# A change to a kernel

A Trainium2 kernel in raw Bass. Each change is traced through the code before it is run; then its result is given, and at the end why.

## The inputs

From the reference program:

~~~python
D_MODEL = 1024
BATCH = 1
SEQ = 256
DEPTH = 2
DEC_BATCH = 8
DEC_SEQ = 8
PAST_LEN = 256
PAGE_SIZE = 128
N_MIXERS = 2
N_ATTN_LAYERS = (DEPTH + 1) // 2
N_RET_LAYERS = DEPTH // 2
ATTN_HEADS = 16
ATTN_HEAD_DIM = 64
ATTN_WIDTH = ATTN_HEADS * ATTN_HEAD_DIM
IDX_HEADS = 8
IDX_DIM = 64
IDX_TOPK_MAX = 256
Q_BLOCK = 128
ROPE_THETA = 10000.0
ATTN_IN = 3 * ATTN_WIDTH + IDX_HEADS * IDX_DIM + IDX_DIM + IDX_HEADS
RET_HEADS = 4
RET_QK_DIM = D_MODEL // RET_HEADS
RET_V_DIM = 2 * D_MODEL // RET_HEADS
RET_CHUNK = 128
RET_IN = 2 * RET_HEADS * RET_QK_DIM + 2 * RET_HEADS * RET_V_DIM
N_EXPERTS = 16
N_GROUPS = 4
EXPERTS_PER_GROUP = N_EXPERTS // N_GROUPS
TOPK_EXPERTS = 2
EXPERT_DIM = D_MODEL // 2
DEEPNORM_ALPHA = (2 * DEPTH) ** 0.25
DEEPNORM_BETA = (8 * DEPTH) ** -0.25
LN_EPS = 1e-5
kernel_name = "hybrid_dsa_retention_moe_step"
F32 = jnp.float32
_drawn_inputs = setup_inputs
def setup_inputs(seed: int = 0) -> dict:
    key = jax.random.key(seed)
    ks = jax.random.split(key, 24)
    n_pages = PAST_LEN // PAGE_SIZE
    used = DEC_BATCH * n_pages
    pool = used + used // 4
    def nrm(k, shape, scale):
        return jax.random.normal(k, shape, F32) * scale
    return {
        'x_prompt': nrm(ks[0], (BATCH, SEQ, D_MODEL), 1.0),
        'x_sample': nrm(ks[1], (DEC_BATCH, DEC_SEQ, D_MODEL), 1.0),
        'cache_k': nrm(ks[2], (N_ATTN_LAYERS, pool, PAGE_SIZE, ATTN_HEADS, ATTN_HEAD_DIM), 1.0),
        'cache_v': nrm(ks[3], (N_ATTN_LAYERS, pool, PAGE_SIZE, ATTN_HEADS, ATTN_HEAD_DIM), 1.0),
        'cache_idx_k': nrm(ks[4], (N_ATTN_LAYERS, pool, PAGE_SIZE, IDX_DIM), 1.0),
        'state_ret': nrm(ks[5], (N_RET_LAYERS, DEC_BATCH, RET_HEADS, RET_QK_DIM, RET_V_DIM), 0.3),
        'page_table': jax.random.permutation(ks[6], pool)[:used].reshape(DEC_BATCH, n_pages).astype(jnp.int32),
        'w_in_attn': nrm(ks[7], (N_ATTN_LAYERS, D_MODEL, ATTN_IN), D_MODEL ** -0.5),
        'w_out_attn': nrm(ks[8], (N_ATTN_LAYERS, ATTN_WIDTH, D_MODEL), ATTN_WIDTH ** -0.5 * DEEPNORM_BETA),
        'w_in_ret': nrm(ks[9], (N_RET_LAYERS, D_MODEL, RET_IN), D_MODEL ** -0.5),
        'ret_norm_gain': 1.0 + nrm(ks[10], (N_RET_LAYERS, RET_HEADS * RET_V_DIM), 0.02),
        'w_out_ret': nrm(ks[11], (N_RET_LAYERS, RET_HEADS * RET_V_DIM, D_MODEL), (RET_HEADS * RET_V_DIM) ** -0.5 * DEEPNORM_BETA),
        'w_router': nrm(ks[12], (D_MODEL, N_EXPERTS), D_MODEL ** -0.5),
        'b_router': nrm(ks[13], (N_EXPERTS,), 0.01),
        'w_exp_gate': nrm(ks[14], (DEPTH, N_EXPERTS, D_MODEL, EXPERT_DIM), D_MODEL ** -0.5),
        'w_exp_up': nrm(ks[15], (DEPTH, N_EXPERTS, D_MODEL, EXPERT_DIM), D_MODEL ** -0.5),
        'w_exp_down': nrm(ks[16], (DEPTH, N_EXPERTS, EXPERT_DIM, D_MODEL), EXPERT_DIM ** -0.5 * DEEPNORM_BETA),
        'ln_gain': 1.0 + nrm(ks[17], (DEPTH, 2, D_MODEL), 0.02),
        'ln_bias': nrm(ks[18], (DEPTH, 2, D_MODEL), 0.02),
    }
def setup_inputs(seed=0):
    import zlib
    import numpy as np
    out = dict(_drawn_inputs(seed))
    spreads = {}
    factors = {'ret_norm_gain': 5.353}
    for name, (base, spread) in spreads.items():
        noise = np.random.default_rng([zlib.crc32(name.encode()), seed]).standard_normal(out[name].shape)
        drawn = base * np.exp(spread * noise) if base else spread * noise
        out[name] = __import__('jax').numpy.asarray(drawn.astype(out[name].dtype))
    for name, factor in factors.items():
        out[name] = (out[name] * factor).astype(out[name].dtype)
    return out
~~~

## The kernel

This version passes the check below. Parts that the changes do not touch are left out, as marked.

~~~python
from contextlib import ExitStack
import numpy as np
import concourse.bass as bass
from concourse import mybir
ALU = mybir.AluOpType
ACT = mybir.ActivationFunctionType
AX = mybir.AxisListType.X
F32 = mybir.dt.float32
F32R = mybir.dt.float32r
I32 = mybir.dt.int32
D = 1024
KC = D // 128
PROMPT, NSEQ, DSEQ = 256, 8, 8
SAMPLE = NSEQ * DSEQ
TOK = PROMPT + SAMPLE
ROWS = [128, 128, 64]
PAST, PAGE = 256, 128
HEADS, HD = 16, 64
# ... lines 19 to 21 left out
RH, RQ, RV = 4, 256, 512
# ... lines 23 to 30 left out
IN_ORDER = (6, 7, 0, 1, 2, 3, 4, 5)
# ... lines 32 to 37 left out
    place, before, high, high_before, held = {}, {}, {}, {}, {}
# ... lines 39 to 92 left out
def psum_uses():
    count, use = [0] * 8, {}
    def take(key, bank):
        use[key] = (bank, count[bank])
        count[bank] += 1
# ... lines 98 to 169 left out
        for t in range(3):
            take(("proj", 0, t, u), 2 * t + u)
    turn("x1")
    moe(0)
    turn("x2")
    for n in range(8):
        for t in range(3):
# ... lines 177 to 194 stand in the diff
            if n:
                take(("oturn", n - 1, t), 4 + (3 * n + t) % 2)
    for t in range(3):
        take(("oturn", 3, t), 4 + t % 2)
    for u in range(2):
        for t in range(3):
            take(("proj", 1, t, u), 2 * t + u)
# ... lines 202 to 204 left out
USE = psum_uses()
# ... lines 206 to 208 left out
RET_C = {"rrope": 3 * 2 * 128, "decay": RH * 256, "sdecay": RH * 64, "qdecay": 2 * RH * DSEQ,
         "kdecay": 2 * RH, "ksel": NSEQ * RH}
def constants():
# ... lines 212 to 239 left out
    lg = np.log(1.0 - 2.0 ** (-5.0 - np.arange(RH)))
# ... lines 241 to 243 left out
    c["decay"] = np.where(diff >= 0, np.exp(diff * lg[None, :, None]) * ks, 0).reshape(128, -1)
    sd = np.zeros((128, RH, 64))
# ... lines 246 to 257 left out
GAMMA8 = [float(np.exp(DSEQ * np.log(1.0 - 2.0 ** (-5.0 - h)))) for h in range(RH)]
def nth(key, p):
    if isinstance(p, int):
        return USE[key(p)]
    (b, n1), (_, n2) = USE[key(1)], USE[key(2)]
    assert all(USE[key(i)] == (b, n1 + (i - 1) * (n2 - n1)) for i in range(1, NE // 2 - 1))
# ... lines 264 to 277 left out
def build(nc, A, O):
    with ExitStack() as ctx:
        def sb(name, width, dt=F32, rows=128):
            return ctx.enter_context(nc.sbuf_tensor(name, [rows, width], dt))
        def sem(name):
            return ctx.enter_context(nc.semaphore(name))
# ... lines 284 to 298 left out
        epst = sb("epst", 1)
# ... lines 300 to 305 left out
        arena = sb_with_parts("arena", ARENA)
        bank = [ctx.enter_context(nc.psum_tensor(f"bank{b}", [128, 512], F32)) for b in range(8)]
# ... lines 308 to 372 left out
        RC = columns(part(sum(RET_C.values()), 0), RET_C)
# ... lines 374 to 376 left out
        kt = kt_flat.rearrange("p (t h d) -> p t h d", t=3, h=RH)
        rqT = part(KC * TOK).rearrange("p (c t) -> p c t", c=KC)
        rkT = part(KC * TOK).rearrange("p (c t) -> p c t", c=KC)
        roT = arena[:, at[0] - 2 * KC * TOK:at[0]].rearrange("p (c t) -> p c t", c=2 * KC)
        gain = part(RH * RV // 128)
        inn = part(384)
        rst = part(3 * 20).rearrange("p (t j) -> p t j", t=3)
# ... lines 384 to 386 left out
        st_out = part(1024).rearrange("p (b n) -> p b n", b=2)
# ... lines 388 to 419 left out
        sto_stored = [sem("sto_stored0"), sem("sto_stored1")]
        rvar, rstd, rnmr, o_ready = sem("rvar"), sem("rstd"), sem("rnmr"), sem("o_ready")
        qm_ready, kd_ready, go_ready = sem("qm_ready"), sem("kd_ready"), sem("go_ready")
        high_ready, low_ready, first_low_ready, x_high = (sem("high_ready"), sem("low_ready"), sem("first_low_ready"),
                                                          sem("x_high"))
        ro_high, ro_ready, rout_used = sem("ro_high"), sem("ro_ready"), sem("rout_used")
        half_ready, silu_ready = sem("half_ready"), sem("silu_ready")
        NIN = len(IN_ORDER)
        block = ctx.enter_context(nc.Block())
        NPAIR = NE // 2
        def wait_full(eng, *key):
            b, n = USE[key]
            eng.wait_ge(bank_full[b], n + 1)
            return bank[b]
        def wait_emptied(eng, *key):
            b, n = USE[key]
            eng.wait_ge(bank_free[b], n + 1)
        def freed(key):
            return bank_free[USE[key][0]]
# ... lines 439 to 478 left out
        def high_part(act, d):
            key = PARTED[d]
            wait_landed(act, key)
            wait_let_go(act, HIGH_BEFORE[key])
            for k in ([slice(0, 4), slice(4, 8)] if d == 0 else [slice(0, 8)]):
                act.activation(rounded(key)[:, k], weights(key)[:, k], ACT.Copy).then_inc(high_ready, 1)
# ... lines 485 to 554 left out
        def _(pool):
# ... lines 556 to 561 left out
            pool.memset(epst[:, :], EPS).then_inc(zeroed, 1)
# ... lines 563 to 574 left out
            for t in range(3):
                pool.wait_ge(r_ready, 3 + t + 1)
                pool.dma_start(token_rows(O["ik_p"], O["ik_s"], t), R[0:ROWS[t], t, 0:ID]).then_inc(tile_stored[t], 16)
            for d in (3, 4, 5):
                low_part(pool, d)
            for n in (4, 5):
# ... lines 581 to 583 left out
                for t in range(3):
                    pool.wait_ge(r_ready, 3 * n + t + 1)
                    pool.dma_start(token_rows(O["k_p"], O["k_s"], t)[:, (n - 4) * 512:(n - 3) * 512],
                                   R[0:ROWS[t], t, :]).then_inc(tile_stored[t], 16)
            for t in range(3):
                wait_emptied(pool, "in", 7, t)
                pool.dma_start(token_rows(O["v_p"], O["v_s"], t), V[0:ROWS[t], t, :]).then_inc(v_stored, 16)
            pool.wait_ge(relu_used, IH)
            wait_full(pool, "ikturn", NSEQ - 1)
            ln_load(0)
            pool.wait_ge(v_stored, 3 * 16)
            pool.wait_ge(x_ready, 3)
            ln_load(1)
            low_part(pool, NIN)
            pool.wait_ge(x_ready, 6)
            pool.dma_start(arena[:, 0:sum(RET_C.values())], A["c_ret"]).then_inc(ret_c_in, 16)
# ... lines 600 to 614 stand in the diff
                low_part(pool, NIN + n)
            pool.wait_ge(x_ready, 9)
            ln_load(3)
            for t in range(3):
                pool.wait_ge(x_ready, 9 + t + 1)
                pool.dma_start(token_rows(O["y_p"], O["y_s"], t), X[0:ROWS[t], t, :]).then_inc(y_stored, 16)
            for t in range(3):
                pool.wait_ge(tile_stored[t], 3 * 16)
            for b in range(2):
                pool.wait_ge(sto_stored[b], RH * 16)
# ... lines 625 to 629 left out
        def before_overflow(key, L):
            keys = list(USE)
            return keys.index(key) <= keys.index(("scatter", L, NPAIR - 1, 5))
        def experts_pe(pe, L, fill, full):
            def nfill(key, p):
                b, n = nth(key, p)
                pe.wait_ge(bank_free[b], n)
                return bank[b]
# ... lines 638 to 643 left out
            ps = fill(("counts", L))
# ... lines 645 to 647 left out
            ps = fill(("totals", L))
# ... lines 649 to 651 left out
            def gather(p, q):
# ... lines 653 to 655 left out
                for h in range(2):
                    ps = nfill(key(h), x) if not (q is None and p == 0) else fill(("gather", L, 0, h))
# ... lines 658 to 663 left out
            def scatter(q, key_p):
                for j in range(6):
# ... lines 666 to 669 left out
                    pe.matmul(bank[b][0:r, :], GT[:, t * 128:t * 128 + r], ys[:, h * 512:(h + 1) * 512],
# ... lines 671 to 768 left out
        def _(pe):
            def fill(key):
                b, n = USE[key]
                if n:
                    pe.wait_ge(bank_free[b], n)
                return bank[b]
            def full(key):
                return bank_full[USE[key][0]]
# ... lines 777 to 852 left out
            for n in range(8):
# ... lines 854 to 856 left out
                for t in range(3):
# ... lines 858 to 864 left out
                    project(fill(("in", n, t)), t, x_parts, parts(key), width_of(key), halfway=halfway).then_inc(full(("in", n, t)), 1)
# ... lines 866 to 935 left out
            for s in range(NSEQ + 1):
# ... lines 937 to 948 left out
                if 0 <= b < NSEQ:
                    pe.wait_ge(p_s, b + 1)
                    ps = fill(("pturn_s", b))
# ... lines 952 to 954 left out
                if s < NSEQ:
                    ps = fill(("sattn", s))
# ... lines 957 to 964 left out
                if 0 <= b < NSEQ:
                    raw = slot(PLACE["cache", b])
                    ps = fill(("pv_s", b))
# ... lines 968 to 980 left out
            for u in range(2):
                wait_landed(pe, ("out", u))
                for t in range(3):
# ... lines 984 to 987 left out
                    project(fill(("proj", 0, t, u)), t, lambda t, _, k: oT[:, k, t * 128:t * 128 + ROWS[t]], [weights(("out", u))]).then_inc(full(("proj", 0, t, u)), 1)
            turn("x1", 0, route(0))
            experts_pe(pe, 0, fill, full)
            turn("x2", 3)
            for n in range(8):
                pe.wait_ge(low_ready, NIN + n)
                for t in range(3):
# ... lines 995 to 997 left out
                    project(fill(("rin", n, t)), t, x_parts, parts(("rin", n))).then_inc(full(("rin", n, t)), 1)
                    if 0 < n <= 4:
                        i = n - 1
                        src = RR[:, (3 * i + t) % 2, :] if i < 2 else kt[:, t, 2 * (i - 2):2 * (i - 2) + 2].rearrange("p h d -> p (h d)")
                        pe.wait_ge(rk_ready, 3 * i + t + 1)
                        ps = fill(("rturn", i, t))
                        r = ROWS[t]
                        for c in range(4):
                            last = pe.transpose(ps[:, c * 128:c * 128 + r], src[0:r, c * 128:(c + 1) * 128], ident[0:r, 0:r])
                        last.then_inc(full(("rturn", i, t)), 1)
            for t in range(3):
                for n in range(4):
# ... lines 1010 to 1035 stand in the diff
                    last = pe.matmul(ps[0:64, h * 64:(h + 1) * 64], rkT[:, 2 * h + c, PROMPT:TOK], rqT[:, 2 * h + c, PROMPT:TOK],
                                     start=(c == 0), stop=(c == 1))
            last.then_inc(full(("sinner",)), 1)
            wait_emptied(pe, "sinner")
            pe.wait_ge(qm_ready, 1)
            so = [fill(("so", g)) for g in range(2)]
            for s in range(NSEQ):
                g = s // 4
                if s % 4 == 0:
                    for h in range(RH):
                        pe.matmul(so[g][32 * h:32 * h + 32, :], innS[0:64, h, 32 * g:32 * g + 32], v[0:64, 2, h, :], start=True, stop=False)
                wait_landed(pe, ("state", s))
                st = weights(("state", s))
                for c in range(2):
                    for h in range(RH):
                        last = pe.matmul(so[g][32 * h:32 * h + 32, :], QM[:, 2 * h + c, s, :], st[:, 2 * h + c, :],
                                         start=False, stop=(s % 4 == 3 and c == 1))
                if s % 4 == 3:
                    last.then_inc(full(("so", g)), 1)
                pe.wait_ge(kd_ready, s + 2)
                for j in range(8):
                    h, c = j // 2, j % 2
# ... lines 1058 to 1063 stand in the diff
                r = ROWS[t]
                for c in range(4):
                    last = pe.transpose(ps[:, c * 128:c * 128 + r], v[0:r, t, n, c * 128:(c + 1) * 128], ident[0:r, 0:r])
                last.then_inc(full(("oturn", n, t)), 1)
            for n in range(4):
                pe.wait_ge(low_ready, NIN + 8 + n)
                for t in range(3):
                    project(fill(("rin", 8 + n, t)), t, x_parts, parts(("rin", 8 + n))).then_inc(full(("rin", 8 + n, t)), 1)
                    if n:
# ... lines 1073 to 1083 stand in the diff
                    for t in range(3):
                        last = project(banks[t], t, gated, parts(("rout", 2 * u + kh)), start=(kh == 0), stop=(kh == 1))
                        if kh:
                            last.then_inc(full(("proj", 1, t, u)), 1)
                        elif t == 2:
                            last.then_inc(rout_used, 1)
            turn("x3", 6, route(1))
            experts_pe(pe, 1, fill, full)
        def norm_act(act, j):
            for t in range(3):
                act.wait_ge(var_ready, 3 * j + t + 1)
                r = ROWS[t]
                act.activation(sv[0:r, t, 0:1], mv[0:r, t, 1:2], ACT.Sqrt, bias=epst[0:r, 0:1]).then_inc(std_ready, 1)
        def experts_act(act, L):
            def nth_full(key, p):
                b, n = nth(key, p)
                act.wait_ge(bank_full[b], n + 1)
                return bank[b], bank_free[b]
            for t in range(3):
                act.wait_ge(x_ready, 6 * L + t + 1)
                act.activation(Y[0:ROWS[t], t, :], X[0:ROWS[t], t, :], ACT.Copy, scale=ALPHA).then_inc(y_begun, 1)
# ... lines 1105 to 1129 left out
            def over_body(n, b, e):
                moves = [(1, lambda: act.activation(xs[:, :, 0:64], bank[0][:, :].rearrange("p (c s) -> p c s", c=KC), ACT.Copy)),
                         (2, lambda: act.activation(sil[0:64, :], bank[2][0:64, :], ACT.Silu)),
                         (4, lambda: act.activation(hT[:, :, 0:64], bank[4][:, :].rearrange("p (m s) -> p m s", m=4)[:, :, 0:64], ACT.Copy)),
                         (5, lambda: act.activation(GT[0:64, :], bank[5][0:64, 0:TOK], ACT.Copy)),
                         (6, lambda: act.activation(ys[0:64, 0:512], bank[6][0:64, :], ACT.Copy)),
                         (7, lambda: act.activation(ys[0:64, 512:1024], bank[7][0:64, :], ACT.Copy))]
# ... lines 1137 to 1142 left out
        def _(act):
# ... lines 1144 to 1146 left out
            def turned(name):
                for t in range(3):
                    for h in range(2):
# ... lines 1150 to 1153 left out
                        copy(single(out) if parted else out, ps[:, :].rearrange("p (c t) -> p c t", c=4)[:, :, 0:r])\
                            .then_inc(x_high if parted else freed((name, t, h)), 1)
            def staged(key, t, out, func=ACT.Copy, width=512):
                ps = wait_full(act, *key)
                if t < 2:
                    act.activation(out[:, 0:width], ps[:, 0:width], func).then_inc(freed(key), 1)
# ... lines 1160 to 1164 left out
            def index_step(k):
# ... lines 1166 to 1169 left out
                if k < NSEQ:
                    ps = wait_full(act, "ikturn", k)
                    copy(kiS[0:64, k % 2, 0:PAST], ps[0:64, 0:PAST])
                    copy(kiS[64:128, k % 2, 0:PAST], ps[0:64, 0:PAST]).then_inc(freed(("ikturn", k)), 1)
                if 0 < k <= NSEQ:
                    s = k - 1
                    ps = wait_full(act, "sindex", s)
                    act.activation(reluS[0:64, s % 2, :], ps[0:64, 0:KEYS], ACT.Relu, scale=ID ** -0.5).then_inc(freed(("sindex", s)), 1)
# ... lines 1178 to 1183 left out
            for n in range(8):
# ... lines 1185 to 1188 left out
                for t in range(3):
# ... lines 1190 to 1196 left out
                    if 0 < n <= 6:
# ... lines 1198 to 1201 left out
                        if i == 1:
                            copy(kiT[:, t * 128:t * 128 + r], ps[:, 0:r]).then_inc(freed(("inturn", i, t)), 1)
                        else:
                            copy(dst[:, :, t * 128:t * 128 + r], view).then_inc(freed(("inturn", i, t)), 1)
                    if n >= 5:
                        index_step(k - 15)
                if n == 2:
                    ps = wait_full(act, "wturn")
                    copy(wiT[0:IH, :], ps[0:IH, 0:64]).then_inc(freed(("wturn",)), 1)
                if n == 3:
                    m = 0
                    for qt in range(2):
                        nk = 128 * (qt + 1)
                        for cc in range(2):
                            for par in range(2):
# ... lines 1217 to 1219 left out
                                act.activation(relu[:, m % 2, 0:2 * nk], ps[:, 0:2 * nk], ACT.Relu, scale=ID ** -0.5)\
                                   .then_inc(freed(("index", qt, cc, par)), 1)
                                m += 1
            index_step(NSEQ + 1)
            for n in range(16 + 2):
                m = n - 2
                if m >= 0:
                    w = 256 * (m // 8 + 1)
                    ps = wait_full(act, "pturn", m)
                    copy(PT[:, m % 2, 0:w], ps[:, 0:w]).then_inc(freed(("pturn", m)), 1)
                if n < 16:
# ... lines 1231 to 1233 left out
                    for j in range(2):
                        last = act.activation(P[:, n % 3, j * nk:(j + 1) * nk], P[:, n % 3, j * nk:(j + 1) * nk], ACT.Exp,
                                              bias=small[:, c + 2 + j:c + 3 + j], scale=HD ** -0.5, accum_out=small[:, c + 4 + j:c + 5 + j])
                    last.then_inc(exp_ready, 1)
                if m >= 0:
# ... lines 1239 to 1241 left out
                    copy(oT[o:o + 64, 2 * cc:2 * cc + 2, qt * 128:(qt + 1) * 128],
                         ps[o:o + 64, 0:256].rearrange("p (c t) -> p c t", c=2)).then_inc(freed(("pv", m)), 1)
            for s in range(NSEQ + 1):
                if s < NSEQ:
# ... lines 1246 to 1248 left out
                    for j in range(2):
                        ps = wait_full(act, "kturn", s, j)
                        copy(KT[:, 2 * j:2 * j + 2, 0:PAST], ps[:, :].rearrange("p (c k) -> p c k", c=2)).then_inc(freed(("kturn", s, j)), 1)
                if s:
# ... lines 1253 to 1255 left out
                    copy(PT[0:64, b % 2, 256:384], ps[0:64, 256:384]).then_inc(freed(("pturn_s", b)), 1)
                if s < NSEQ:
# ... lines 1258 to 1260 left out
                    act.activation(P[:, s % 2, 0:KEYS], ps[:, 0:KEYS], ACT.Exp, bias=small[:, c + 1:c + 2], scale=HD ** -0.5,
                                   accum_out=small[:, c + 2:c + 3]).then_inc(freed(("sattn", s)), 1)
# ... lines 1263 to 1265 left out
            high_part(act, NIN)
            norm_act(act, 1)
            turned("x2")
            for n in range(8):
                if n < 7:
                    high_part(act, NIN + n + 1)
                for t in range(3):
                    k = 3 * n + t
                    if n < 4:
                        if k >= 2:
                            act.wait_ge(re_used, k - 1)
                        staged(("rin", n, t), t, RE[:, k % 2, :])
                    else:
                        staged(("rin", n, t), t, v[:, t, n - 4, :])
                    if 0 < n <= 4:
                        i, r = n - 1, ROWS[t]
# ... lines 1282 to 1311 stand in the diff
                copy(single(high), rlow[n][:, :, cols]).then_inc(ro_high, 1)
            for n in range(4):
                high_part(act, NIN + 9 + n)
                for t in range(3):
                    k = 3 * n + t
                    if k >= 2:
# ... lines 1318 to 1321 left out
            high_part(act, NIN + 13)
            for t in range(3):
                round_gated(3, t)
            for n in (14, 15):
                high_part(act, NIN + n)
# ... lines 1327 to 1333 left out
        def experts_dve(dve, L, step):
            def nth_full(key, p):
                b, n = nth(key, p)
                dve.wait_ge(bank_full[b], n + 1)
                return bank[b], bank_free[b]
# ... lines 1339 to 1342 left out
            def first_max(values, weights_, width, out, tmp, top, mark):
                step(dve.tensor_reduce(top, values, AX, ALU.max))
                step(dve.tensor_tensor(tmp, values, over16(top, width), ALU.is_equal))
                step(dve.tensor_tensor(tmp, tmp, weights_.unsqueeze(1).to_broadcast([128, 3, width]), ALU.mult))
# ... lines 1347 to 1357 left out
            dve.tensor_copy(e3[0:64, 2, :], ps[0:64, 2 * NE:3 * NE]).then_inc(freed(("router", L)), 1)
# ... lines 1359 to 1363 left out
            step(dve.reciprocal(one[2], one[1]))
            step(dve.tensor_tensor(e3, e3, over16(one[2]), ALU.mult))
# ... lines 1366 to 1378 left out
            step(dve.tensor_scalar(four[7], four[5], 1.0, BIG, ALU.subtract, ALU.mult))
# ... lines 1380 to 1394 left out
            dve.tensor_tensor(chosen, chosen, over16(C["valid"]), ALU.mult).then_inc(chosen_ready, 1)
# ... lines 1396 to 1400 left out
            dve.scalar_tensor_tensor(out=place, in0=ps[:, 0:3 * NE].rearrange("p (t e) -> p t e", t=3), scalar=1.0, in1=chosen,
                                     op0=ALU.add, op1=ALU.mult).then_inc(freed(("counts", L)), 1)
# ... lines 1403 to 1426 left out
            def pair(p, first=False, final=False):
# ... lines 1428 to 1435 left out
                dve.tensor_tensor(hid, sil, ps[:, :], ALU.mult).then_inc(free, 1)
# ... lines 1437 to 1450 left out
            dve.tensor_reduce(one[7][:, 0:1], ps[:, 0:NE], AX, ALU.max).then_inc(freed(("totals", L)), 1)
# ... lines 1452 to 1463 left out
            def over_body(n, b, e):
# ... lines 1465 to 1475 left out
                dve.tensor_tensor(hid[0:64, :], sil[0:64, :], bank[3][0:64, :], ALU.mult).then_inc(S["dve"], 1)
                for j in range(6):
# ... lines 1478 to 1480 left out
                    dve.tensor_tensor(y, y, bank[OVER_BANK[j]][0:ROWS[t], :], ALU.add).then_inc(S["dve"], 1)
# ... lines 1482 to 1485 left out
        def _(dve):
            step = Chain(dve, dve_step)
            def rope(x, y, a, table, nh, d, r, used, ready):
# ... lines 1489 to 1494 left out
                dve.tensor_tensor(y[:, :, 1, :], x[:, :, 0, :], sin, ALU.mult).then_inc(used[0], 1)
# ... lines 1496 to 1504 left out
            def fold(count, key, out, width=512):
                dve.wait_ge(half_ready, count)
                ps, out = bank[USE[key][0]], out[0:64, 0:width]
                dve.tensor_tensor(out, out, ps[64:128, 0:width], ALU.add).then_inc(freed(key), 1)
# ... lines 1509 to 1539 left out
            def low_x(name, count):
                for t in range(3):
                    for h in range(2):
# ... lines 1543 to 1547 left out
                        dve.tensor_tensor(single(low), ps[:, :].rearrange("p (c t) -> p c t", c=4)[:, :, 0:r], single(high),
                                          ALU.subtract).then_inc(freed((name, t, h)), 1)
# ... lines 1550 to 1558 left out
            dve.tensor_tensor(WP[0:64], AC["wsel"][0:64].rearrange("p (s t) -> p s t", s=NSEQ),
                              ps[0:64, 0:64].unsqueeze(1).to_broadcast([64, NSEQ, 64]), ALU.mult).then_inc(freed(("wspread",)), 1)
# ... lines 1561 to 1611 left out
            dve.tensor_tensor(masked, ps[0:64, 0:KEYS], AC["scausal"][0:64, :], ALU.min).then_inc(freed(("sscore",)), 1)
            wait_emptied(dve, "sscore")
            sample_choice = choose(masked, 64, TOPK_S, AC["scausal"][0:64, :], masked)
            def scale(n):
# ... lines 1616 to 1620 left out
                dve.tensor_tensor(view, view, small[:, c + 6:c + 8].unsqueeze(2).to_broadcast([128, 2, nk]), ALU.mult).then_inc(p_ready, 1)
            for n in range(16):
# ... lines 1623 to 1629 left out
                dve.tensor_tensor(view, ps[:, 0:2 * nk].rearrange("p (j k) -> p j k", j=2),
                                  bias_p[:, qt, 0:nk].unsqueeze(1).to_broadcast([128, 2, nk]), ALU.add).then_inc(freed(("attn", qt, cc, par)), 1)
                wait_emptied(dve, "attn", qt, cc, par)
                step(dve.tensor_reduce(small[:, c:c + 2], view, AX, ALU.max))
                dve.tensor_scalar(small[:, c + 2:c + 4], small[:, c:c + 2], -HD ** -0.5, None, ALU.mult).then_inc(max_ready, 1)
# ... lines 1635 to 1646 left out
            for s in range(NSEQ + 2):
                if s < NSEQ:
# ... lines 1649 to 1656 left out
                    for j in range(2, 4):
                        ps = wait_full(dve, "kturn", s, j)
                        dve.tensor_copy(KT[:, 2 * j:2 * j + 2, 0:PAST], ps[:, :].rearrange("p (c k) -> p c k", c=2)).then_inc(freed(("kturn", s, j)), 1)
                if s >= 2:
# ... lines 1661 to 1666 left out
                    last.then_inc(freed(("oturn_s", b)), 1)
                if s < NSEQ:
# ... lines 1669 to 1671 left out
                    dve.tensor_scalar(small[:, c + 1:c + 2], small[:, c:c + 1], -HD ** -0.5, None, ALU.mult).then_inc(max_s, 1)
                    wait_emptied(dve, "sattn", s)
                    step(dve.reciprocal(small[:, c + 3:c + 4], small[:, c + 2:c + 3]))
                    dve.tensor_scalar(P[:, s % 2, 0:KEYS], P[:, s % 2, 0:KEYS], small[:, c + 3:c + 4], None, ALU.mult).then_inc(p_s, 1)
                if 0 < s <= NSEQ:
                    b = s - 1
                    ps = wait_full(dve, "pv_s", b)
                    dve.tensor_tensor(osel.rearrange("p (h d) -> p h d", h=4), ps[:, 0:256].rearrange("p (h d) -> p h d", h=4),
                                      AC["hsel"].unsqueeze(2).to_broadcast([128, 4, HD]), ALU.mult).then_inc(freed(("pv_s", b)), 1)
                    wait_emptied(dve, "pv_s", b)
                    dve.tensor_reduce(O2, osel.rearrange("p (h d) -> p d h", h=4), AX, ALU.add).then_inc(o2_s, 1)
            def norm(L, k):
                j = 2 * L + k
                S = Y if k else X
                def summed(t, u):
# ... lines 1687 to 1696 left out
                    last.then_inc(freed(("proj", L, t, u)), 1)
                    wait_emptied(dve, "proj", L, t, u)
                    step(dve.bn_stats(bnst[0:r, t, 6 * u:6 * u + 6], X[0:r, t, u * 512:(u + 1) * 512]))
                def moments(t):
                    r = ROWS[t]
                    if k:
                        dve.bn_stats(bnst[0:r, t, 0:6], S[0:r, t, 0:512])
                        step(dve.bn_stats(bnst[0:r, t, 6:12], S[0:r, t, 512:1024]))
                    else:
                        summed(t, 1)
                    dve.bn_aggr(mv[0:r, t, :], bnst[0:r, t, :].rearrange("p (u s) -> p u s", u=2)).then_inc(var_ready, 1)
                def apply(t):
# ... lines 1709 to 1712 left out
                    step(dve.scalar_tensor_tensor(out=X[0:r, t, :], in0=S[0:r, t, :], scalar=mv[0:r, t, 0:1], in1=lng[0:r, :],
                                                  op0=ALU.subtract, op1=ALU.mult))
                    dve.wait_ge(std_ready, 3 * j + t + 1)
                    step(dve.reciprocal(sv[0:r, t, 1:2], sv[0:r, t, 0:1]))
                    dve.scalar_tensor_tensor(out=X[0:r, t, :], in0=X[0:r, t, :], scalar=sv[0:r, t, 1:2], in1=lnb[0:r, :],
                                             op0=ALU.mult, op1=ALU.add).then_inc(x_ready, 1)
# ... lines 1719 to 1731 left out
            table_r = RC["rrope"].rearrange("p (t u d) -> p t u d", t=3, u=2)
            for n in range(4):
                for t in range(3):
                    k, r = 3 * n + t, ROWS[t]
                    if t == 2:
                        fold(NIN + n + 1, ("rin", n, t), RE[:, k % 2, :])
# ... lines 1738 to 1746 left out
                    else:
                        out = kt[:, t, 2 * (n - 2):2 * (n - 2) + 2].rearrange("p h d -> p (h d)")
                    rope(RE[:, k % 2, :], out, rropeA, table_r[:, t], 2, RQ, r, (re_used, k + 1), rk_ready)
            fold(NIN + 5, ("rin", 4, 2), v[:, 2, 0, :])
# ... lines 1751 to 1753 left out
            kp = kt[:, 0:2].rearrange("p t h d -> p (t h) d")
            dve.tensor_tensor(kp, kp, RC["kdecay"].unsqueeze(2).to_broadcast([128, 2 * RH, RQ]), ALU.mult).then_inc(kd_ready, 1)
            for n in range(2):
                wait_full(dve, "rturn", n, 2)
                wait_emptied(dve, "rturn", n, 2)
            dve.wait_ge(rk_ready, 12)
            step(dve.memset(QM, 0.0))
            decay = RC["qdecay"].rearrange("p (x q) -> p x q", x=2 * RH)
            for s in range(NSEQ):
                last = dve.tensor_tensor(QM[:, :, s, 8 * (s % 4):8 * (s % 4) + 8], rqT[:, :, PROMPT + 8 * s:PROMPT + 8 * s + 8],
                                         decay, ALU.mult)
# ... lines 1765 to 1788 stand in the diff
            ksel = RC["ksel"].rearrange("p (s h) -> p s h", s=NSEQ)
            for s in range(NSEQ):
                if s:
                    wait_full(dve, "update", s - 1, 7)
                dve.tensor_tensor(kd[0:64], kt[0:64, 2], ksel[0:64, s, :].unsqueeze(2).to_broadcast([64, RH, RQ]), ALU.mult)\
                   .then_inc(kd_ready, 1)
                st = weights(("state", s))
                for j in range(8):
                    ps = wait_full(dve, "update", s, j)
                    dve.scalar_tensor_tensor(out=st[:, j, :], in0=st[:, j, :], scalar=GAMMA8[j // 2], in1=ps[:, :],
                                             op0=ALU.mult, op1=ALU.add).then_inc(freed(("update", s, j)), 1)
            for g in range(2):
                ps = wait_full(dve, "so", g)
                if g:
# ... lines 1803 to 1817 stand in the diff
                dve.wait_ge(ro_high, 3 * n + t + 1)
                cols, high = gated_places(n, t)
                dve.tensor_tensor(single(rlow[n][:, :, cols]), rlow[n][:, :, cols], single(high),
                                  ALU.subtract).then_inc(ro_ready, 1)
            dve.wait_ge(gain_in, 16)
            for n in range(4):
                for t in range(3):
                    k, r = 3 * n + t, ROWS[t]
                    if t == 2:
                        fold(NIN + 8 + n + 1, ("rin", 8 + n, t), RE[:, k % 2, :])
                        dve.wait_ge(silu_ready, n + 1)
                    wait_emptied(dve, "rin", 8 + n, t)
                    dve.tensor_tensor(v[0:r, t, n, :], v[0:r, t, n, :], RE[0:r, k % 2, :], ALU.mult).then_inc(go_ready, 1)
# ... lines 1831 to 1845 left out
OUTS = {"y_p": ((PROMPT, D), (1, PROMPT, D)), "y_s": ((SAMPLE, D), (NSEQ, DSEQ, D)),
# ... lines 1847 to 1850 left out
        "state_p": ((RH, RQ, RV), (1, 1, RH, RQ, RV)), "state_s": ((NSEQ, RH, RQ, RV), (1, NSEQ, RH, RQ, RV))}
# ... lines 1852 to 1863 left out
~~~

## The check

Each version is built for the chip and then run in the instruction-level simulator with its race detector on. The run must end, and the outputs must be finite and agree with the reference within bounds. A version can fail by a data race, a semaphore race, a deadlock, NaN or inf, wrong values, a read of memory that it has not written, or a refusal by the build. The simulator fills memory that was never written with NaN and refuses most reads of bytes that still belong to an earlier tile. The race detector takes semaphore waits and drains, with what follows from them, as order. Queue order serves between TensorE's matmuls and transposes, except in the row-tile case below; on another engine it does not order a compute instruction's write after an earlier compute instruction's read, whatever the distance. It also counts as data races, when nothing orders them, two engines on one PSUM bank and 32-partition quadrant, reads included; two matmuls from different row tiles of one tiling mode into one bank and quadrant; and two Pool instructions in which different Q7 cores both read or both write the same 16 partitions, the cores being counted from each operand's start partition. A wait on an engine's compute instruction covers its earlier compute instructions. Most reads of SBUF or PSUM bytes last written under another tensor's name are refused, padding included.

## Change 1, to the kernel above

~~~diff
--- before.py
+++ after.py
@@ -177,18 +177,18 @@
             take(("rin", n, t), (3 * n + t) % 4)
             if 0 < n <= 4:
                 take(("rturn", n - 1, t), 4 + (3 * n + t) % 2)
+    take(("sinner",), 1)
+    take(("so", 0), 6)
+    take(("so", 1), 7)
+    for s in range(NSEQ):
+        for j in range(8):
+            take(("update", s, j), 2 + j % 4)
     for h in range(RH):
         take(("inner", h), 0)
         take(("rstate", h, 0), 4)
         take(("rstate", h, 1), 5)
         take(("ro", h, 0), 2 if h % 2 == 0 else 6)
         take(("ro", h, 1), 3 if h % 2 == 0 else 7)
-    take(("sinner",), 1)
-    take(("so", 0), 6)
-    take(("so", 1), 7)
-    for s in range(NSEQ):
-        for j in range(8):
-            take(("update", s, j), 2 + j % 4)
     for n in range(4):
         for t in range(3):
             take(("rin", 8 + n, t), (3 * n + t) % 4)
@@ -600,15 +600,16 @@
             pool.dma_start(gain, A["ret_norm_gain"][0].rearrange("(c p) -> p c", p=128), allow_slow_non_contiguous=True).then_inc(gain_in, 16)
             for n in range(1, 8):
                 low_part(pool, NIN + n)
-            for n in range(2 * RH):
-                wait_emptied(pool, "rstate", n // 2, n % 2)
-                pool.dma_start(O["state_p"][n // 2, (n % 2) * 128:(n % 2 + 1) * 128, :], st_out[:, n % 2, :]).then_inc(sto_stored[n % 2], 16)
             for s in range(NSEQ):
                 wait_emptied(pool, "update", s, 7)
                 pool.dma_start(O["state_s"][s].rearrange("h (c p) n -> p (h c) n", p=128),
                                weights(("state", s))).then_inc(state_stored[s], 16)
                 if s == 5:
                     low_part(pool, NIN + 8)
+            for n in range(2 * RH):
+                wait_emptied(pool, "rstate", n // 2, n % 2)
+                pool.dma_start(O["state_p"][n // 2, (n % 2) * 128:(n % 2 + 1) * 128, :], st_out[:, n % 2, :]).then_inc(sto_stored[n % 2], 16)
+            wait_emptied(pool, "inner", RH - 1)
             pool.wait_ge(kd_ready, NSEQ + 1)
             ln_load(2)
             for n in range(9, 16):
@@ -1010,26 +1011,6 @@
                     wait_emptied(pe, "rturn", n, t)
                 for n in range(4, 8):
                     wait_emptied(pe, "rin", n, t)
-            for h in range(RH):
-                ps = fill(("inner", h))
-                for c in range(2):
-                    pe.matmul(ps[:, 0:256], rkT[:, 2 * h + c, 0:128], rqT[:, 2 * h + c, 0:256], start=(c == 0), stop=(c == 1))
-                for c in range(2):
-                    last = pe.matmul(ps[:, 256:384], rkT[:, 2 * h + c, 128:256], rqT[:, 2 * h + c, 128:256], start=(c == 0), stop=(c == 1))
-                last.then_inc(full(("inner", h)), 1)
-                if h == 0:
-                    pe.wait_ge(kd_ready, 1)
-                for c in range(2):
-                    ps = fill(("rstate", h, c))
-                    for t in range(2):
-                        last = pe.matmul(ps[:, :], kt[:, t, h, c * 128:(c + 1) * 128], v[:, t, h, :], start=(t == 0), stop=(t == 1))
-                    last.then_inc(full(("rstate", h, c)), 1)
-                wait_emptied(pe, "inner", h)
-                ps = fill(("ro", h, 0))
-                pe.matmul(ps[:, :], inn[:, 0:128], v[:, 0, h, :], start=True, stop=True).then_inc(full(("ro", h, 0)), 1)
-                ps = fill(("ro", h, 1))
-                pe.matmul(ps[:, :], inn[:, 128:256], v[:, 0, h, :], start=True, stop=False)
-                pe.matmul(ps[:, :], inn[:, 256:384], v[:, 1, h, :], start=False, stop=True).then_inc(full(("ro", h, 1)), 1)
             ps = fill(("sinner",))
             for h in range(RH):
                 for c in range(2):
@@ -1058,6 +1039,26 @@
                     ps = fill(("update", s, j))
                     pe.matmul(ps[:, :], kd[0:64, h, c * 128:(c + 1) * 128], v[0:64, 2, h, :],
                               start=True, stop=True).then_inc(full(("update", s, j)), 1)
+            for h in range(RH):
+                ps = fill(("inner", h))
+                for c in range(2):
+                    pe.matmul(ps[:, 0:256], rkT[:, 2 * h + c, 0:128], rqT[:, 2 * h + c, 0:256], start=(c == 0), stop=(c == 1))
+                for c in range(2):
+                    last = pe.matmul(ps[:, 256:384], rkT[:, 2 * h + c, 128:256], rqT[:, 2 * h + c, 128:256], start=(c == 0), stop=(c == 1))
+                last.then_inc(full(("inner", h)), 1)
+                if h == 0:
+                    pe.wait_ge(kd_ready, 1)
+                for c in range(2):
+                    ps = fill(("rstate", h, c))
+                    for t in range(2):
+                        last = pe.matmul(ps[:, :], kt[:, t, h, c * 128:(c + 1) * 128], v[:, t, h, :], start=(t == 0), stop=(t == 1))
+                    last.then_inc(full(("rstate", h, c)), 1)
+                wait_emptied(pe, "inner", h)
+                ps = fill(("ro", h, 0))
+                pe.matmul(ps[:, :], inn[:, 0:128], v[:, 0, h, :], start=True, stop=True).then_inc(full(("ro", h, 0)), 1)
+                ps = fill(("ro", h, 1))
+                pe.matmul(ps[:, :], inn[:, 128:256], v[:, 0, h, :], start=True, stop=False)
+                pe.matmul(ps[:, :], inn[:, 256:384], v[:, 1, h, :], start=False, stop=True).then_inc(full(("ro", h, 1)), 1)
             def turn_o(n, t):
                 pe.wait_ge(go_ready, 3 * n + t + 1)
                 ps = fill(("oturn", n, t))
@@ -1073,11 +1074,11 @@
                         turn_o(n - 1, t)
             for t in range(3):
                 turn_o(3, t)
-            pe.wait_ge(ro_ready, 12)
             for u in range(2):
                 banks = [fill(("proj", 1, t, u)) for t in range(3)]
                 for kh in range(2):
                     pe.wait_ge(low_ready, NIN + 12 + 2 * u + kh)
+                    pe.wait_ge(ro_ready, 6 * (kh + 1))
                     def gated(t, part, k):
                         c = KC * kh + k
                         return single((rlow[c // 4][:, c % 4, :] if part else roT[:, c, :])[:, t * 128:t * 128 + 128])
@@ -1282,30 +1283,30 @@
                         ps = wait_full(act, "rturn", i, t)
                         dst = (rqT if i < 2 else rkT)[:, 4 * (i % 2):4 * (i % 2) + 4, t * 128:t * 128 + r]
                         copy(dst, ps[:, :].rearrange("p (c t) -> p c t", c=4)[:, :, 0:r]).then_inc(freed(("rturn", i, t)), 1)
+            high_part(act, NIN + 8)
+            for g in range(2):
+                act.wait_ge(rvar, g + 1)
+                act.activation(rst[:, 2, 14:15], rst[:, 2, 13:14], ACT.Sqrt, bias=epst[:, 0:1]).then_inc(rstd, 1)
+                act.wait_ge(rnmr, g + 1)
+                for h in range(RH):
+                    ps = bank[USE["so", g][0]]
+                    o = 32 * h
+                    last = act.activation(v[32 * g:32 * g + 32, 2, h, :], ps[o:o + 32, :], ACT.Identity,
+                                          bias=rst[o:o + 32, 2, 16:17], scale=rst[o:o + 32, 2, 15:16])
+                last.then_inc(freed(("so", g)), 1)
             for h in range(RH):
                 for c in range(2):
                     ps = wait_full(act, "rstate", h, c)
                     if h:
                         act.wait_ge(sto_stored[c], 16 * h)
                     copy(st_out[:, c, :], ps[:, :]).then_inc(freed(("rstate", h, c)), 1)
-                act.wait_ge(rvar, h + 1)
+                act.wait_ge(rvar, 2 + h + 1)
                 act.activation(rst[:, 0:2, 14:15], rst[:, 0:2, 13:14], ACT.Sqrt, bias=epst[:, 0:1]).then_inc(rstd, 1)
-                act.wait_ge(rnmr, h + 1)
+                act.wait_ge(rnmr, 2 + h + 1)
                 for t in range(2):
                     ps = wait_full(act, "ro", h, t)
                     act.activation(v[:, t, h, :], ps[:, :], ACT.Identity, bias=rst[:, t, 16:17], scale=rst[:, t, 15:16])\
                        .then_inc(freed(("ro", h, t)), 1)
-            high_part(act, NIN + 8)
-            for g in range(2):
-                act.wait_ge(rvar, RH + g + 1)
-                act.activation(rst[:, 2, 14:15], rst[:, 2, 13:14], ACT.Sqrt, bias=epst[:, 0:1]).then_inc(rstd, 1)
-                act.wait_ge(rnmr, RH + g + 1)
-                for h in range(RH):
-                    ps = bank[USE["so", g][0]]
-                    o = 32 * h
-                    last = act.activation(v[32 * g:32 * g + 32, 2, h, :], ps[o:o + 32, :], ACT.Identity,
-                                          bias=rst[o:o + 32, 2, 16:17], scale=rst[o:o + 32, 2, 15:16])
-                last.then_inc(freed(("so", g)), 1)
             def round_gated(n, t):
                 wait_emptied(act, "oturn", n, t)
                 cols, high = gated_places(n, t)
@@ -1765,24 +1766,6 @@
             last.then_inc(qm_ready, 1)
             for n in (5, 6, 7):
                 fold(NIN + n + 1, ("rin", n, 2), v[:, 2, n - 4, :])
-            for h in range(RH):
-                ps = wait_full(dve, "inner", h)
-                dve.tensor_tensor(inn[:, 0:256], ps[:, 0:256], RC["decay"][:, h * 256:(h + 1) * 256], ALU.mult)
-                dve.tensor_tensor(inn[:, 256:384], ps[:, 256:384], RC["decay"][:, h * 256:h * 256 + 128], ALU.mult)\
-                   .then_inc(freed(("inner", h)), 1)
-                for t in range(2):
-                    ps = wait_full(dve, "ro", h, t)
-                    step(dve.bn_stats(rst[:, t, 0:6], ps[:, :]))
-                    last = dve.bn_aggr(rst[:, t, 12:14], rst[:, t, 0:6])
-                    if t == 0:
-                        step(last)
-                last.then_inc(rvar, 1)
-                dve.wait_ge(rstd, h + 1)
-                step(dve.reciprocal(rst[:, 0:2, 15:16], rst[:, 0:2, 14:15]))
-                dve.scalar_tensor_tensor(out=rst[:, 0:2, 16:17], in0=rst[:, 0:2, 12:13], scalar=-1.0, in1=rst[:, 0:2, 15:16],
-                                         op0=ALU.mult, op1=ALU.mult).then_inc(rnmr, 1)
-                for t in range(2):
-                    wait_emptied(dve, "ro", h, t)
             ps = wait_full(dve, "sinner")
             dve.tensor_tensor(innS[0:64].rearrange("p h i -> p (h i)"), ps[0:64, 0:256], RC["sdecay"][0:64, :], ALU.mult)\
                .then_inc(freed(("sinner",)), 1)
@@ -1803,15 +1786,36 @@
                     wait_emptied(dve, "so", 0)
                 step(dve.bn_stats(rst[:, 2, 0:6], ps[:, :]))
                 dve.bn_aggr(rst[:, 2, 12:14], rst[:, 2, 0:6]).then_inc(rvar, 1)
-                dve.wait_ge(rstd, RH + g + 1)
+                dve.wait_ge(rstd, g + 1)
                 step(dve.reciprocal(rst[:, 2, 15:16], rst[:, 2, 14:15]))
                 dve.scalar_tensor_tensor(out=rst[:, 2, 16:17], in0=rst[:, 2, 12:13], scalar=-1.0, in1=rst[:, 2, 15:16],
                                          op0=ALU.mult, op1=ALU.mult).then_inc(rnmr, 1)
             wait_emptied(dve, "so", 1)
+            for h in range(RH):
+                ps = wait_full(dve, "inner", h)
+                dve.tensor_tensor(inn[:, 0:256], ps[:, 0:256], RC["decay"][:, h * 256:(h + 1) * 256], ALU.mult)
+                dve.tensor_tensor(inn[:, 256:384], ps[:, 256:384], RC["decay"][:, h * 256:h * 256 + 128], ALU.mult)\
+                   .then_inc(freed(("inner", h)), 1)
+                for t in range(2):
+                    ps = wait_full(dve, "ro", h, t)
+                    step(dve.bn_stats(rst[:, t, 0:6], ps[:, :]))
+                    last = dve.bn_aggr(rst[:, t, 12:14], rst[:, t, 0:6])
+                    if t == 0:
+                        step(last)
+                last.then_inc(rvar, 1)
+                dve.wait_ge(rstd, 2 + h + 1)
+                step(dve.reciprocal(rst[:, 0:2, 15:16], rst[:, 0:2, 14:15]))
+                dve.scalar_tensor_tensor(out=rst[:, 0:2, 16:17], in0=rst[:, 0:2, 12:13], scalar=-1.0, in1=rst[:, 0:2, 15:16],
+                                         op0=ALU.mult, op1=ALU.mult).then_inc(rnmr, 1)
+                for t in range(2):
+                    wait_emptied(dve, "ro", h, t)
             def gained(n, t):
                 ps = wait_full(dve, "oturn", n, t)
                 r = ROWS[t]
                 cols = gated_places(n, t)[0]
+                if n == 2 and t == 0:
+                    for c in range(2):
+                        dve.wait_ge(sto_stored[c], 16 * RH)
                 dve.tensor_tensor(rlow[n][:, :, cols], ps[:, :].rearrange("p (c t) -> p c t", c=4)[:, :, 0:r],
                                   gain[:, 4 * n:4 * n + 4].unsqueeze(2).to_broadcast([128, 4, r]), ALU.mult).then_inc(freed(("oturn", n, t)), 1)
             def gated_low(n, t):
~~~

### Trace

1. The hunks in order.
- `psum_uses`: the takes of `sinner` (bank 1), `so` (6, 7) and `update` (2 to 5) move ahead of `inner` (0), `rstate` (4, 5) and `ro` (2, 3, 6, 7).
- Pool: the `state_p` stores move behind the `state_s` stores; `wait_emptied(pool, "inner", RH - 1)` is added before `ln_load(2)`.
- PE: the prompt retention loop moves behind the sample loop.
- PE output projection: `ro_ready` 12 becomes `6 * (kh + 1)`.
- ACT: `high_part(act, NIN + 8)` and the `so` loop move ahead of the `rstate`/`ro` loop; the `rvar`/`rnmr` thresholds are renumbered.
- DVE: the prompt loop moves behind the `so` loop; the `rstd` thresholds are renumbered; `gained(2, 0)` waits for both `sto_stored`.

2. Bank numbering. PE now fills `sinner`, `so` 0 and 1, 64 `update`s, then per head `inner`, `rstate` twice, `ro` twice. The take order gives the same order on every bank.
- Bank 2 gets update(s,0), update(s,4) up to s = 7, then ro(0,0), ro(2,0).
- Bank 4 gets update(s,2), update(s,6), then rstate(0..3,0), then `oturn`.
- Bank 6 gets so(0), then ro(1,0), ro(3,0).

Each `fill` waits for `bank_free[b]` to reach the number of earlier uses. The frees of bank 2 come from DVE for `update` and ACT for `ro`. PE cannot fill the later use before the earlier free, so those increments are ordered. One free per use remains: `last.then_inc(freed(("so", g)), 1)` is outside the head loop. No count slips.

3. Do the sample matmuls start before their operands exist? The waits on all `rturn` and on `rin` 4 to 7 stand before `ps = fill(("sinner",))`. DVE makes `kp`, then QM, then the three folds, all before `wait_full(dve, "sinner")`. For `kd_ready`, the prompt decay gives 1 and sample s gives s + 2. PE waits for 2 at s = 0, 5 at s = 3 and 9 at s = 7. The later `pe.wait_ge(kd_ready, 1)` is already met, and its increment did precede. These operands are covered.

4. Statistics semaphores.
- g = 0: DVE raises `rvar` to 1, ACT waits 1 and raises `rstd` to 1, DVE raises `rnmr` to 1. g = 1 uses 2.
- h = 0: `rvar` reaches 3 and ACT waits 2 + 0 + 1 = 3; DVE waits `rstd` 3; `rnmr` is 3.
- h = 2 uses 5, h = 3 uses 6.

The ACT order (so, then heads) equals the DVE order. `wait_emptied(dve, "so", 0)` and then `so` 1 protect `rst[:, 2]`; the `ro` waits at the end of each head protect `rst[:, 0:2]`. All six rounds pair up.

5. Could ACT's `so` result in `v[0:64, 2]` overwrite values still needed? PE reads `v[0:64, 2, h]` in `so` and `update`. DVE reaches the `so` loop after every `update` is full, hence after all those matmuls, and ACT waits for `rvar`. Of `v` and `kt`, the moved prompt matmuls read only `v[:, 0]` and `v[:, 1]`, and `kt[:, t]` for t 0 and 1. The overwritten rows have no later PE reader in this phase.

6. Prompt loop in its new place. DVE writes `inn` for head h after `ro` of h - 1 is emptied; ACT empties only after those matmuls are full. At h = 0, if `inn` shared bytes with a sample buffer, the waits on full updates and `so` already cover their PE readers. DVE `inner` reads bank 0 while PE fills 4 and 5, and `ro` of h = 0 goes to 2 and 3: no shared bank. The Trainium skill's PSUM page demands separation per bank and quadrant, which the full and free pairs give between PE and the engines that read its banks.

7. Deadlock? ACT performs `high_part(NIN + 8)` before `so`, as its relative position was. Pool stores states 0 to 5, does `low_part(NIN + 8)`, stores 6 and 7, then stores `rstate`. DVE's updates need only PE's update fills and the state loads, not the new Pool tail. ACT then copies `rstate`, at h = 1 waiting for `sto_stored[c]` = 16; Pool gets there after states and `low_part`, whose ACT half precedes. Lines of `wait_let_go` and the slot map are left out; the printed order adds no prompt dependence ahead of them. No cycle appears.

8. Could `ln_load(2)` now overwrite RC while `decay` is read? Formerly `kd_ready` = 9 followed the prompt loop; now it precedes it. The last `decay` read is the DVE op freeing `inner` 3, and Pool now waits for it. `sdecay`, `qdecay` and `ksel` are read by DVE before that op, and a wait on an engine's compute instruction covers its earlier compute instructions. This hazard is closed.

9. `st_out` stores are now late. ACT reuse waits for 16, 32, 48. `gained(2, 0)` waits for 64 on each half, exactly 4 stores of 16. The definition of `rlow` is left out, so which chunk overlaps `st_out` is not shown. Would n = 0 or 1 need the wait? The previous `gained` had none, and the printed lines put no completion wait on the last two stores before it; nothing printed shows a need at n below 2. Pool issues these stores before anything depending on `gained(2, 0)`, so the wait ends.

10. roT lies over `rqT` and `rkT`, whose last reader is now `inner` 3. ACT writes roT after `oturn` is emptied; `oturn` follows `inner` 3 on PE, and the skill's TensorE page says matmuls complete in program order. `kt` as a possible neighbour of `rlow` is covered by the same `oturn` full.

11. Split `ro_ready`. For kh = 0, c is 0 to 7, so `rlow[0]`, `rlow[1]` and roT chunks 0 to 7: n = 0, 1 times three tiles is 6 increments. For kh = 1, c is 8 to 15 and 12 are required. `gated_low` waits `ro_high` = 3n + t + 1, so six means both halves of those tiles. The call order at lines 1831 to 1845 is left out, but the numbering of `ro_high` presumes n-major order. `fill(("proj", 1, 2, 0))` on bank 4 still waits for oturn(3, 2). Remaining writers touch `rlow[2..3]` and chunks 8 to 15 only.

12. Weighing. Bank order, statistics counts, `v` and RC lifetimes, and the split wait each agree. The riskiest new access is the late `st_out` store against `gained`, met by `dve.wait_ge(sto_stored[c], 16 * RH)`; the unseen `rlow` and slot map leave some doubt. The forecast is that the version passes.

Verdict before the run: it passes the check (chance of passing: 85 in 100).

### Result

The version passed the check.

## Why change 1 passed

A near version failed with a data race:

~~~text
RaceCondition: Single-core race (core 0)
WRITE(arena) without proper synchronization with prior op READ(arena) that updates sto_stored0 to 64, but this WRITE only waited on sto_stored0 >= 48. The prior op is SDMA packets on SWDGE queue 0 (qPoolDynamic) engines 0,1,2,3,4,5,6,7,8,9,10,11,12,13,14,15 (#50 on engine 0).
Prior Instruction I-929 :  PL DMACopy wait:S[bank_free4]>=92 out=[dt.float32@out_state_p_set+393216:[[512, 128], [1, 512]]] in=[dt.float32@arena_set+18228:[[22030, 128], [1, 512]]] queue=qPoolDynamic mode=Copy oob_is_err=True cce_op=AluOpType.bypass single_packet=False ant_dge_precooked=False  update:S[sto_stored0]+=16
[cut]
~~~

From that version to this one:

~~~diff
--- before.py
+++ after.py
@@ -1814,4 +1814,7 @@
                 r = ROWS[t]
                 cols = gated_places(n, t)[0]
+                if n == 2 and t == 0:
+                    for c in range(2):
+                        dve.wait_ge(sto_stored[c], 16 * RH)
                 dve.tensor_tensor(rlow[n][:, :, cols], ps[:, :].rearrange("p (c t) -> p c t", c=4)[:, :, 0:r],
                                   gain[:, 4 * n:4 * n + 4].unsqueeze(2).to_broadcast([128, 4, r]), ALU.mult).then_inc(freed(("oturn", n, t)), 1)
~~~

The change could most easily have broken at `st_out`. Pool now issues the `state_p` stores behind all the `state_s` stores, so the last stores of its two halves end late. ACT waits only for `act.wait_ge(sto_stored[c], 16 * h)`, at most 48, before it refills a half. Each half has four stores, so its last one completes at 64. The line that closes the gap is `dve.wait_ge(sto_stored[c], 16 * RH)` for both halves, ahead of `gained(2, 0)`.

The near version lacks exactly those lines. Its message names I-929, which reads 512 columns of the arena into `out_state_p` at offset 393216. That is 3 * 256 * 512, so h = 3, c = 0. It raises `sto_stored0` to 64, while the later WRITE had waited only for 48. The writer is cut from the message; it is likely the `gained` write into `rlow[2]`, and the definition of `rlow` is left out.

The rule comes from the message: an engine's write over bytes that a DMA reads must be ordered after that DMA's completion, as the wait for its full count does here. In the earlier kernel the `state_p` stores were issued before the `state_s` stores; what ordered the last of them before the reuse is not printed, and likely came through later waits.

The trace in hindsight. The forecast was right. Step 9 decided it: four stores of 16 per half give 64, and `gained(2, 0)` waits for both halves. The counts in steps 2, 4 and 11 also hold on recount. Step 9 rested on left-out lines for the overlap of `rlow` with `st_out`, and step 7 on the unseen slot map and `wait_let_go`. Step 10's remark on `kt` beside `rlow` was a guess at the layout. The pass settles, for the simulator, the doubts about the slot map and about n = 0 and 1, which need no such wait. Behaviour on a chip was not run.

To carry over. When a reordering moves DMA stores later on their queue, count each staging buffer's last store and check that the next writer of those bytes, also under another view of the arena, is ordered after that store's completion, as by a wait for the full count, and not just after the count that refilled the buffer.
